# A change to a kernel

A Trainium2 kernel in raw Bass. Each change is traced through the code before it is run; then its result is given, and at the end why.

## The inputs

From the reference program:

~~~python
D_MODEL = 2048
BATCH = 1
SEQ = 256
DEPTH = 1
EPS = 1e-6
SSD_WIDTH = D_MODEL // 2
SSD_HEAD_DIM = 64
SSD_HEADS = SSD_WIDTH // SSD_HEAD_DIM
SSD_GROUPS = 2
SSD_STATE = 128
SSD_CONV = 4
SSD_CHUNK = 128
ATT_WIDTH = D_MODEL - SSD_WIDTH
ATT_HEAD_DIM = 128
ATT_HEADS = ATT_WIDTH // ATT_HEAD_DIM
ATT_KV_HEADS = 4
IDX_HEADS = 16
IDX_HEAD_DIM = 64
IDX_TOPK_MAX = 256
Q_BLOCK = 128
D_FF = 4 * D_MODEL
MIX_WIDTH = SSD_WIDTH + ATT_WIDTH
DT_COL_SCALE = 0.1
N_Z = SSD_WIDTH
N_BC = SSD_GROUPS * SSD_STATE
CONV_CH = SSD_WIDTH + 2 * N_BC
N_DT = SSD_HEADS
N_Q = ATT_HEADS * ATT_HEAD_DIM
N_KV = ATT_KV_HEADS * ATT_HEAD_DIM
N_QI = IDX_HEADS * IDX_HEAD_DIM
N_KI = IDX_HEAD_DIM
N_WI = IDX_HEADS
IN_SIZES = (N_Z, CONV_CH, N_DT, N_Q, N_KV, N_KV, N_QI, N_KI, N_WI)
IN_WIDTH = N_Z + CONV_CH + N_DT + N_Q + 2 * N_KV + N_QI + N_KI + N_WI
N_MIXERS = 4
FOX_HEADS = 16
FOX_HEAD_DIM = D_MODEL // FOX_HEADS
LRU_WIDTH = 2688
LRU_BLOCKS = 16
CONV_WIDTH = 4
LRU_C = 8.0
def setup_inputs(seed=0):
    out = dict(first_inputs(seed))
    for name, value in second_inputs(seed + 1).items():
        if name != "x":
            out[name + "_2"] = value
    return out
def setup_inputs(seed=0):
    import zlib
    import numpy as np
    out = dict(_drawn_inputs(seed))
    spreads = {}
    factors = {'conv_b': 6.945,
     'g_ssd': 12.521,
     'g_q': 8.0,
     'g_k': 8.0,
     'g_kidx': 4.6,
     'g_mlp': 3.274,
     'fox_b_f_2': 24.48,
     'norm_g_2': 8.0}
    for name, (base, spread) in spreads.items():
        noise = np.random.default_rng([zlib.crc32(name.encode()), seed]).standard_normal(out[name].shape)
        drawn = base * np.exp(spread * noise) if base else spread * noise
        out[name] = __import__('jax').numpy.asarray(drawn.astype(out[name].dtype))
    for name, factor in factors.items():
        out[name] = (out[name] * factor).astype(out[name].dtype)
    return out
~~~

## The kernel

This version passes the check below. Parts that the changes do not touch are left out, as marked.

~~~python
from contextlib import ExitStack
import concourse.bass as bass
from concourse import mybir
P = 128
TOK = 256
NT = TOK // P
D = 2048
KT = D // P
EPS = 1e-6
NEG = -1e30
SSD_W, HEADS_S, HD_S, GROUPS, STATE, TAPS = 1024, 16, 64, 2, 128, 4
HPG = HEADS_S // GROUPS
# ... lines 13 to 28 left out
F = 4 * D
HALF = F // 2
UP = HALF // 512
DOWN = D // 512
HT = HALF // P
# ... lines 34 to 37 left out
PAIR = 2 * 512
SLOTS = HALF // (2 * P)
# ... lines 40 to 52 left out
def hybrid_then_fox(nc, x, g_mix, w_in, conv_w, conv_b, dt_bias, a_log, d_skip, g_ssd, g_q, g_k,
                    g_kidx, w_out, g_mlp, w_up, w_down, norm_g, mlp_w1, mlp_w2, fox_w_in, fox_b_f,
                    fox_w_out, out):
    ctx = ExitStack()
    with ctx:
        def sem(name):
            return ctx.enter_context(nc.semaphore(name))
# ... lines 60 to 82 left out
        T = {}
# ... lines 84 to 121 left out
        arena = lined_up(region(arena, [("raw", slots, F32)], [("wl", slots, F32R)]))
        raw, wl = T["raw"], T["wl"]
# ... lines 124 to 155 left out
        region(at, [("NPf", [P, KT, 2 * HEADS_F], F32R), ("NRf", [P, KT, HEADS_F], F32)])
        low = region(at, [("FV", [P, NT, D], F32), ("PTf", [P, HEADS_F, 3 * P], F32)])
        region(low, [("Lf", [P, 2, 3 * P], F32),
                    ("FS", [P, 10, NT * HEADS_F], F32), ("FB", [P, HEADS_F], F32),
                    ("CT", [HEADS_F, TOK], F32),
                    ("BT", [P, 8, 3 * P], F32), ("Uf", [P, P], F32), ("ONE", [P, P], F32),
                    ("FST", [P, 16], F32), ("RCf", [P, TOK], F32)],
               [("FTT", [2 * HEADS_F, TOK], F32)])
        SM, VB, PR, PC, SQS, DTS, FMm, Um, Vm, MK = (T[n] for n in "SM VB PR PC SQS DTS FMm Um Vm MK".split())
        CB, BM, Y, XD, E, GS, XC, PTm, XDD, ST = (T[n] for n in "CB BM Y XD E GS XC PTm XDD ST".split())
        GR = T["GR"]
        U, Q, K, Z, QI, R, QT, KTt, KI2, KIT = (T[n] for n in "U Q K Z QI R QT KTt KI2 KIT".split())
        SC, WK, GT, EQ, CS, M8, Lm, V = (T[n] for n in "SC WK GT EQ CS M8 Lm V".split())
        HB, FQ, hh, hl, RB, FK, G1, FV, PTf = (T[n] for n in "HB FQ hh hl RB FK G1 FV PTf".split())
        Lf, FS, FB, CT, BT, Uf, ONE = (T[n] for n in "Lf FS FB CT BT Uf ONE".split())
        kept_x = nc.dram_tensor("kept_x", (TOK, D), F32).ap().rearrange("(t p) n -> p t n", p=P)
        sums = nc.dram_tensor("key_sums", (HEADS_F, TOK), F32).ap()
        FST, G = T["FST"], T["G"]
        narrow = {0: (T["NHm"], T["NRm"], T["NLm"]), 2: (T["NPf"][:, :, 0:HEADS_F], T["NRf"], T["NPf"][:, :, HEADS_F:])}
        NPf = T["NPf"]
        SMT, FTT = T["SMT"], T["FTT"]
        RCm, RCf = T["RCm"], T["RCf"]
        bank = [ctx.enter_context(nc.psum_tensor(f"bank{i}", [P, 512], F32)) for i in range(8)]
        acc = [[bank[0], bank[1]], [bank[2], bank[3]]]
        side = bank[4:8]
        raw_landed = [sem(f"raw_landed{i}") for i in range(4)]
        hi_ready = sem("hi_ready")
        lo_ready = sem("lo_ready")
        chunk_used = sem("chunk_used")
        acc_freed = [[sem(f"acc_freed{p}{b}") for b in range(2)] for p in range(2)]
        side_full = [sem(f"side_full{i}") for i in range(4)]
        side_free = [sem(f"side_free{i}") for i in range(4)]
        x_landed = [sem(f"x_landed{i}") for i in range(8)]
        g_landed = sem("g_landed")
        narrow_landed = sem("narrow_landed")
        narrow_high = sem("narrow_high")
        narrow_low = sem("narrow_low")
        g1_landed = sem("g1_landed")
        vec_landed = sem("vec_landed")
        gs_landed = sem("gs_landed")
        fb_landed = sem("fb_landed")
        sums_stored = sem("sums_stored")
        bias_landed = sem("bias_landed")
        bias_ready = sem("bias_ready")
        x_kept = sem("x_kept")
        x_back = sem("x_back")
        comb_part = sem("comb_part")
        comb_sums = sem("comb_sums")
        comb_high = sem("comb_high")
        comb_low = sem("comb_low")
        mixed_right = sem("mixed_right")
        mixed_part = sem("mixed_part")
        mixed_sums = sem("mixed_sums")
        mixed_high = sem("mixed_high")
        mixed_low = sem("mixed_low")
        pair_part = sem("pair_part")
        pair_side = sem("pair_side")
        pair_early = sem("pair_early")
        consts_ready = sem("consts_ready")
        pool_order = sem("pool_order")
        dve_order = sem("dve_order")
        act_order = sem("act_order")
        sum_ready = sem("sum_ready")
        ssq_ready = sem("ssq_ready")
        var_ready = sem("var_ready")
        std_ready = sem("std_ready")
        gmix_landed = sem("gmix_landed")
        gains_ready = sem("gains_ready")
        piece_landed = [sem(f"piece_landed{k}") for k in range(KT)]
        piece_high = sem("piece_high")
        opening_low = sem("opening_low")
        piece_low = sem("piece_low")
        xh_ready = sem("xh_ready")
        part_ready = sem("part_ready")
        sq_ready = sem("sq_ready")
        hh_ready = sem("hh_ready")
        hl_ready = sem("hl_ready")
        out_stored = sem("out_stored")
        x_final = sem("x_final")
        tail_tokens = sem("tail_tokens")
        tail_summed = sem("tail_summed")
        tail_squared = sem("tail_squared")
        tail_mean = sem("tail_mean")
        tail_root = sem("tail_root")
        tail_inverse = sem("tail_inverse")
        norm_tokens = sem("norm_tokens")
        norm_squared = sem("norm_squared")
        norm_mean = sem("norm_mean")
        norm_root = sem("norm_root")
        norm_inverse = sem("norm_inverse")
        norm_summed = sem("norm_summed")
        norm_low = sem("norm_low")
        step = {n: sem(n) for n in (
            "ki_var", "ki_std", "ki_rows", "scores_used",
            "qk_var", "qk_std", "qk_normed", "logits_ready", "exp_ready", "probs_ready",
            "oh_ready", "norm_turned", "norm_high", "norm_half", "fqk_part", "fqk_ready", "conv_start", "conv_done", "silu_done",
            "dt_a", "dt_b", "adt_ready", "decay_in", "m_ready",
            "st_ready", "z_gated", "y_ready", "yss_ready", "y_var", "y_std",
            "yn_ready", "skip_ready", "fl_ready", "f_a", "f_b", "lf_ready", "rs_ready", "hb_gained")}
        block = ctx.enter_context(nc.Block())
        WIN = [("qi", C_QI), ("qi", C_QI + 512),
# ... lines 257 to 265 left out
        B_WOUT, O_WOUT = B_WIN + len(WIN), O_WIN + len(WIN)
        B_M1, O_M1 = B_WOUT + DOWN, O_WOUT + DOWN
        B_HALF = UP + 2 * DOWN
        def up_acc(half, n):
            return 2 * n - (1 if half == 0 and n else 0)
        O_DOWN = [up_acc(half, UP) for half in range(2)]
        O_HALF = O_DOWN[0] + DOWN
        B_FOX, O_FOX = B_M1 + 2 * B_HALF, O_M1 + O_HALF + O_DOWN[1] + DOWN
        def fox_acc(n):
            return O_FOX + (2 * n - (1 if n else 0) if n <= 8 else 7 + n)
        B_FOUT, O_FOUT = B_FOX + len(FOX), fox_acc(len(FOX))
        B_M2, O_M2 = B_FOUT + DOWN, O_FOUT + DOWN
        B_END = B_M2 + 2 * B_HALF
        narrow_chunks = ({B_WIN + n for n, (kind, _) in enumerate(WIN) if kind in TFORM}
                         | {B_FOX, B_M1, B_M2})
        wide_chunks = ({B_FOX + n for n, (kind, _) in enumerate(FOX) if n and kind in TFORM}
                       | {b0 + half * B_HALF + n for b0 in (B_M1, B_M2) for half in range(2) for n in range(UP)}
                       - narrow_chunks)
        PHASES = {b: (1, 1) for b in narrow_chunks}
        PHASES.update((b, (3, 0)) for b in wide_chunks)
        for b0 in (B_M1, B_M2):
            for half in range(2):
                first = b0 + half * B_HALF + (half == 0)
                lead, rest = ((3, 2), (3, 0)) if half else ((1, 3), (1, 0))
                PHASES.update((b, rest) for b in wide_chunks if first <= b < first + UP)
                PHASES[first, 0] = lead
        def slot(buffer, b, j):
            high, low = PHASES.get((b, j), PHASES.get(b, (0, 0)))
            at = j * SLOT + ASIDE * (high if buffer is wh else low)
            return buffer[:, at:at + 4 * 512].rearrange("p (k n) -> p k n", n=512)
# ... lines 296 to 299 left out
        MIX_AT = {4: ["params"], 7: [("narrow", 0)], 8: [("narrow_rows", 0), ("rbc", 0)], 10: ["ki"],
                  11: [("score", 0), ("score", 1)],
                  12: [("cum", 0), ("cum", 1), ("score", 2), ("score", 3)],
                  17: [("seg", 0, 0), ("seg", 0, 1)], 18: [("seg", 0, 2), ("seg", 0, 3)],
                  25: [("xst", 0), ("xst", 1)], 26: [("xst", 2), ("xst", 3)], 27: [("xst", 4), "cb"],
                  30: [("diag", 0, 0), ("diag", 0, 1)],
                  32: [("state", 0), ("state", 1), ("seg", 1, 0), ("seg", 1, 1)],
                  33: [("seg", 1, 2), ("seg", 1, 3)],
                  34: [("qkt", n) for n in range(3)], 35: [("qkt", n) for n in range(3, 6)],
                  36: [("diag", 1, 0), ("diag", 1, 1)],
                  37: [("off", 0), ("off", 1), ("S", 0, 0), ("S", 0, 1)], 38: [("S", 0, 2), ("S", 0, 3)],
                  39: [("S", 0, 4), ("S", 0, 5)], 40: [("PT", 0, 0), ("PT", 0, 1), ("S", 0, 6), ("S", 0, 7)],
                  41: [("PT", 0, 2), ("PT", 0, 3)],
                  43: [("PT", 0, 4), ("PT", 0, 5)], 44: [("yt", 0), ("yt", 1)],
                  45: [("yt", 2), ("yt", 3), ("PT", 0, 6), ("PT", 0, 7)] + [("O", 0, n) for n in range(4)],
                  46: [("O", 0, n) for n in range(4, 8)]}
        for g in range(4, 12, 2):
            MIX_AT[11 + g // 2] = [("score", g), ("score", g + 1)]
        FOX_S, FOX_PT = 15, 18
        FOX_O = {h: min(37 + h, 47) for h in range(12)}
        FOX_AT = {n: [] for n in range(50)}
        FOX_AT[3].append(("rbc", 2))
        FOX_AT[7].append(("narrow", 2))
        FOX_AT[8].append(("narrow_rows", 2))
        FOX_AT[10].append("fcum")
        for h in range(HEADS_F):
            FOX_AT[FOX_S + 2 * h].append(("S", 1, h))
            FOX_AT[FOX_PT + 2 * h - (h >= 12)].append(("PT", 1, h))
        for h in range(HEADS_F):
            FOX_AT[FOX_O.get(h, 48 if h < 14 else 49)].append(("O", 1, h))
        use("gmix")
        for n in range(8):
            use(("xt", 0, n))
        for n in sorted(MIX_AT):
            for u in MIX_AT[n]:
                use(u)
        for m in (1, 2):
            for n in range(8):
                use(("xt", m, n))
        for n in sorted(FOX_AT):
            for u in FOX_AT[n]:
                use(u)
        for n in range(8):
            use(("xt", 3, n))
        def summed_unit(m, half, i):
            return SUMMED * (m // 3) + half * len(UNITS[0]) + i
        def mixed_unit(m, half, c, i):
            return MIXED * (m // 3) + 2 * half * len(UNITS[0]) + c * len(UNITS[half]) + i
        def units(half, c):
            return SECOND if half and c else UNITS[half]
        def parts(m, half, c):
            return PARTS * (m // 3) + 11 * half + 6 * c
        def mixes(m, half, i):
            if half:
                return [tuple(T[n + str(i % 2)][:, q, :] for n in ("TS", "TH", "TL")) for q in range(3)]
            at = "bx"[m // 3]
            blocks = [tuple(T[n + at][:, q, :] for n in ("TS", "TH", "TL")) for q in range(2)]
            return blocks + [tuple(T[n][:, :] for n in ("RS", "RH", "RL"))]
        def combos(m, half, i):
            at = "bx"[m // 3]
            high, low = "g" if i < 2 or (half, i) == (0, 2) else at, "g" if i < 2 else at
            cs, ch, cl = (T[f"{n}{half}{i}"] for n in ("CS" + low, "CH" + high, "CL" + low))
            parts = [(cs[:, :, :], ch[:, :, :], cl[:, :, :])]
            if kept(half, i) == 3:
                tile = 2 * UNITS[half][i]
                parts.append((T["hh_hl"][:, HT + tile, P:], hh[:, tile, P:], hl[:, tile, P:]))
            return parts
        def combo(m, half, i, q):
            parts = combos(m, half, i)
            if len(parts) == 2 and q == 2:
                return parts[1]
            return tuple(z[:, q - (len(parts) == 2 and q > 2), :] for z in parts[0])
        def left(half, tile, k):
            i = UNITS[half].index(tile // 2) if tile // 2 in UNITS[half] else None
            return P if k == 0 and i is not None and kept(half, i) == 3 else TOK
        def after_slot(b, s):
            return 4 * b + s + 1
        def score_heads(g):
            t, per, n = (0, 4, g) if g < 4 else (1, 2, g - 4)
            return t, per, [n % 2 + 2 * (per * (n // 2) + i) for i in range(per)]
        def ahead(part, b, n):
            if n > (4 if b == 0 else 2):
                part(b + n // 4, n % 4)
        def side_bank(name):
            return side[uses[name][0]]
        def wait_full(eng, name):
            b, n = uses[name]
            eng.wait_ge(side_full[b], n + 1)
        def wait_emptied(eng, name):
            b, n = uses[name]
            eng.wait_ge(side_free[b], n + 1)
        def wait_free(eng, name):
            b, n = uses[name]
            if n:
                eng.wait_ge(side_free[b], n)
        def full(ins, name):
            ins.then_inc(side_full[uses[name][0]], 1)
        def free(ins, name):
            ins.then_inc(side_free[uses[name][0]], 1)
# ... lines 399 to 405 left out
        def _(sp):
            def chunk(w, b, j, k0, col):
# ... lines 408 to 410 left out
                sp.dma_start(slot(raw, b, j), src).then_inc(raw_landed[j], 16)
# ... lines 412 to 414 left out
            def half_panels(w, b, col, kept={}):
                for j in range(4):
                    sp.wait_ge(chunk_used, 4 * b + j - 3)
                    c, r = col + 256 * (j // 2), 8 * P * (j % 2)
                    sp.dma_start(slot(raw, b, j).rearrange("p a (c n) -> p (a c) n", n=256),
                                 w[r:r + 8 * P, c:c + 256].rearrange("(k p) n -> p k n", p=P))\
                      .then_inc(raw_landed[j], 16)
# ... lines 422 to 428 left out
            def mlp(w_a, w_b, b0, last_gain=None):
                for half in range(2):
                    b = b0 + half * B_HALF
                    if half == 0:
                        panel(w_a, b, 0, half * HALF)
                    else:
                        half_panels(w_a, b, half * HALF)
                    for n in range(1, UP):
                        kept = {1: {1: 0, 3: 1}, 2: {1: 2, 3: 3}} if half == 0 and last_gain is not None else {}
                        half_panels(w_a, b + n, half * HALF + 512 * n, kept.get(n, {}))
                    for c in range(2):
                        for i in range(SLOTS):
                            bi, j = b + UP + 4 * c + i // 4, i % 4
                            sp.wait_ge(chunk_used, 4 * bi + j - 3)
                            r = half * HALF + 2 * P * i
                            sp.dma_start(slot(raw, bi, j).rearrange("p (k c) n -> p k (c n)", k=2),
                                         w_b[r:r + 2 * P, PAIR * c:PAIR * c + PAIR].rearrange("(k p) n -> p k n", p=P))\
                              .then_inc(raw_landed[j], 16)
# ... lines 447 to 458 left out
            for k in range(KT):
                sp.dma_start(slot(raw, B_WIN, k // 4)[:, k % 4, :], w_in[0][k * P:(k + 1) * P, C_QI:C_QI + 512])\
# ... lines 461 to 471 left out
            mlp(w_up[0], w_down[0], B_M1)
# ... lines 473 to 477 left out
                if n == 0:
                    narrow_weights(fox_w_in[0], narrow[2][1], 3 * D, HEADS_F, 0)
            for n in range(DOWN):
                panel(fox_w_out[0], B_FOUT + n, 0, 512 * n)
                if n == 0:
                    sp.dma_start(G1[:, :], norm_g[0, 1].unsqueeze(0).broadcast_to([P, D])).then_inc(g1_landed, 16)
            mlp(mlp_w1[0], mlp_w2[0], B_M2, norm_g[0, 3])
            for t in range(NT):
                for q in range(4):
                    cols = slice(512 * q, 512 * q + 512)
                    sp.wait_ge(x_final, 4 * t + q + 1)
                    sp.dma_start(out[0, t * P:(t + 1) * P, cols], X[:, t, cols]).then_inc(out_stored, 16)
            sp.wait_ge(out_stored, 128)
        def landed(b, j):
            return 16 * b
        def split(b, j):
            return 4 * b + j - 3
        @block.gpsimd
        def _(pool):
            def causal(t):
                pool.memset(t[:, :], 0.0).then_inc(pool_order, 1)
            def causal_select(t):
                for c in (0, 2 * P):
                    last = pool.affine_select(out=t[:, c:c + P], in_=t[:, c:c + P], compare_op=ALU.is_ge,
                                              fill=NEG, base=0, pattern=[[-1, P]], channel_multiplier=1)
                return last
            pool.memset(ident[:, :], 0.0).then_inc(pool_order, 1)
            causal(FMm)
            pool.memset(U[:, :, 0:TAPS - 1], 0.0).then_inc(pool_order, 1)
            pool.memset(Um[:, :], 1.0).then_inc(pool_order, 1)
            pool.memset(Vm[:, :], 1.0).then_inc(pool_order, 1)
            pool.wait_ge(pool_order, 5)
            pool.affine_select(out=ident[:, :], in_=ident[:, :], compare_op=ALU.not_equal, fill=1.0, base=0,
                               pattern=[[-1, P]], channel_multiplier=1).then_inc(consts_ready, 1)
            causal_select(FMm).then_inc(consts_ready, 1)
            pool.affine_select(out=Um[:, :], in_=Um[:, :], compare_op=ALU.is_ge, fill=0.0, base=0,
                               pattern=[[1, P]], channel_multiplier=-1)
            pool.affine_select(out=Vm[:, :], in_=Vm[:, :], compare_op=ALU.is_gt, fill=0.0, base=0,
                               pattern=[[-1, P]], channel_multiplier=1).then_inc(consts_ready, 1)
            pool.dma_start(PR[0:48, :], conv_w[0].rearrange("j (i p) -> (j i) p", p=P)).then_inc(vec_landed, 16)
            pool.dma_start(PR[48:60, :], conv_b[0].rearrange("(i p) -> i p", p=P)).then_inc(vec_landed, 16)
            pool.dma_start(PR[60:61, :], g_q[0:1]).then_inc(vec_landed, 16)
            pool.dma_start(PR[61:62, :], g_k[0:1]).then_inc(vec_landed, 16)
            for i, v in enumerate((g_mlp[0], norm_g[0, 0], norm_g[0, 2])):
                pool.dma_start(PR[PARAMS + KT * i:PARAMS + KT * (i + 1), :], v.rearrange("(k p) -> k p", p=P))\
                    .then_inc(vec_landed, 16)
            for c, n, v in ((0, 16, dt_bias), (16, 16, a_log), (32, 16, d_skip), (48, 64, g_kidx)):
# ... lines 525 to 530 stand in the diff
            pool.wait_ge(pool_order, 7)
            pool.affine_select(out=Uf[:, :], in_=Uf[:, :], compare_op=ALU.is_ge, fill=0.0, base=0,
                               pattern=[[1, P]], channel_multiplier=-1).then_inc(consts_ready, 1)
            pool.dma_start(FB[:, :], fox_b_f[0].unsqueeze(0).broadcast_to([P, HEADS_F])).then_inc(fb_landed, 16)
            pool.wait_ge(fb_landed, 16)
            wait_emptied(pool, "fcum")
            pool.dma_start(sums, CT[:, :]).then_inc(sums_stored, 16)
            pool.wait_ge(sums_stored, 16)
            for g in range(4):
                if g > 1:
                    pool.wait_ge(step["logits_ready"], HEADS_A + 4 * (g - 1))
                at = slice(4 * g % 8, 4 * g % 8 + 4)
                for c, w in ((0, P), (P, 2 * P)):
                    pool.dma_start(BT[:, at, c:c + w],
                                   sums[4 * g:4 * g + 4, 0:w].unsqueeze(0).broadcast_to([P, 4, w]))\
                        .then_inc(bias_landed, 16)
                pool.wait_ge(bias_landed, 32 * (g + 1))
                for h in range(4 * g, 4 * g + 4):
                    for c in (0, 2 * P):
                        blk = BT[:, h % 8, c:c + P]
# ... lines 551 to 556 stand in the diff
            def after(ins):
                order[0] += 1
                ins.then_inc(act_order, 1)
                act.wait_ge(act_order, order[0])
            def hi(b, j):
                act.wait_ge(raw_landed[j], landed(b, j))
                act.activation(slot(wh, b, j), slot(raw, b, j), ACT.Copy).then_inc(hi_ready, 1)
            def std(name_in, n_in, name_out, dst, src):
                act.wait_ge(name_in, n_in)
                act.activation(dst, src, ACT.Sqrt).then_inc(name_out, 1)
            def take_quarter(m, q):
                if m == 1:
                    act.wait_ge(chunk_used, 4 * (B_WOUT + DOWN - 1) + q + 1)
                for n in (2 * q, 2 * q + 1):
                    take_pair(m, n)
            def take_pair(m, n):
                wait_full(act, ("xt", m, n))
                for i in range(2):
                    k = 2 * n + i
                    ins = act.activation(XH[:, k, :], side_bank(("xt", m, n))[:, i * TOK:(i + 1) * TOK], ACT.Copy,
                                         scale=gT[:, m * KT + k:m * KT + k + 1])
                ins.then_inc(xh_ready, 1)
            def take_token(n, t):
                tokens = slice(t * P, (t + 1) * P)
                for i in range(2):
                    k = 2 * n + i
                    ins = act.activation(XH[:, k, tokens],
                                         side_bank(("xt", 3, n))[:, i * TOK + t * P:i * TOK + (t + 1) * P], ACT.Copy,
                                         scale=gT[:, 3 * KT + k:3 * KT + k + 1])
                ins.then_inc(xh_ready if t else step["norm_high"], 1)
            def root(m, n):
                std(var_ready, n, std_ready, rstd[:, m, :], rstd[:, m, :])
            def late_norm(m, b):
                hi(b, 0)
                if m == 2:
                    squares(1, 2)
                take_quarter(m, 2)
                hi(b, 1)
                squares(m - 1, 3)
                hi(b, 2)
                take_quarter(m, 3)
            def square_sums(which, q, src):
                act.wait_ge(ssq_ready, 4 * which + q + 1)
                after(act.activation(junk[:, :], src[0], ACT.Square, accum_out=ssq[:, 0, q:q + 1]))
                act.activation(junk[:, :], src[1], ACT.Square, accum_out=ssq[:, 1, q:q + 1]).then_inc(ssq_ready, 1)
            def squares(which, q):
                if which == 2:
                    act.wait_ge(chunk_used, 4 * (B_FOUT + q) + 4)
                    square_sums(which, q, [acc[(O_FOUT + q) % 2][t][:, :] for t in range(NT)])
                else:
                    act.wait_ge(sum_ready, 4 * (which - which // 3) + q + 1)
                    src = HB if which == 4 else X
                    square_sums(which, q, [src[:, t, 512 * q:512 * q + 512] for t in range(NT)])
            def attn_exp(a, h, L, st):
                act.wait_ge(step["logits_ready"], a * HEADS_A + h + 1)
                s0 = 4 * (h % 4)
                for t in range(NT):
                    ins = act.activation(L[:, h % L.shape[1], ctr(t)], L[:, h % L.shape[1], ctr(t)], ACT.Exp,
                                         bias=st[:, s0 + t:s0 + t + 1], accum_out=st[:, s0 + 2 + t:s0 + 3 + t])
                ins.then_inc(step["exp_ready"], 1)
            def attn_pt(a, h, PT):
                wait_full(act, ("PT", a, h))
                free(act.activation(PT[:, h, :], side_bank(("PT", a, h))[:, 0:3 * P], ACT.Copy), ("PT", a, h))
            def take(kind, o, n, b):
                if kind in ("xbc", "fq", "fk"):
                    return
                act.wait_ge(chunk_used, 4 * b + 4)
                if kind == "k":
                    act.wait_ge(step["conv_done"], 12)
                elif kind == "z" and n == 0:
                    wait_full(act, ("qkt", 5))
                src = acc[o % 2][1]
                rows_root = rstd[:, 0, 1:2]
                if kind == "qi":
                    dst, rows_root = QI[:, 4 * n + 2:4 * n + 4, :].rearrange("p f t -> p (f t)"), 1.0
                elif kind in ("k", "v"):
                    dst = {"k": K, "v": V}[kind][:, 1, :]
                elif kind in ("q", "z"):
                    dst = {"q": Q, "z": Z}[kind][:, 1, 512 * n:512 * n + 512]
                else:
                    dst, rows_root = FV[:, 1, 512 * n:512 * n + 512], rstd[:, 2, 1:2]
                if kind in ("k", "q", "z", "v", "fv"):
                    act.wait_ge(step["rs_ready"], 2 if kind == "fv" else 1)
                act.activation(dst, src[0:dst.shape[0], 0:dst.shape[1]], ACT.Copy, scale=rows_root)\
                   .then_inc(acc_freed[o % 2][1], 1)
            def mlp(b0, o0, u0, which):
                m = 3 if which == 4 else 1
                def pair_slot(b, half, c, s):
# ... lines 645 to 651 stand in the diff
                            act.activation(TH[i % 2][:, :, :], TS[i % 2][:, :, :], ACT.Copy).then_inc(mixed_high, 1)
                        else:
                            for ts, th, _ in mixes(m, half, i):
                                ins = act.activation(th, ts, ACT.Copy)
                            ins.then_inc(mixed_high, 1)
                    else:
                        hi(b + s // 4, s % 4)
                def whole(u, o, b):
                    act.wait_ge(chunk_used, 4 * b + 4)
                    for k in range(2):
                        act.wait_ge(hl_ready, 2 * u + k + 1)
                        act.activation(RB[:, k, :], acc[o % 2][k][:, :], ACT.Relu).then_inc(acc_freed[o % 2][k], 1)
                def part(u, o, b, j):
                    act.wait_ge(chunk_used, 4 * b + j + 1)
                    for k in range(2):
                        act.wait_ge(hl_ready, 2 * u + k + 1)
                        act.activation(RB[:, k, TOK:], acc[o % 2][k][:, TOK:], ACT.Copy).then_inc(part_ready, 1)
                def high(u, half, tile, wide):
                    for k in range(2):
                        act.wait_ge(sq_ready, 2 * u + k + 1)
                        f = 2 if wide else 1
                        n = TOK if wide else left(half, tile, k)
                        act.activation(hh[:, tile + f * k:tile + f * k + f, 0:n],
                                       RB[:, k, 0:f * n].rearrange("p (f t) -> p f t", f=f), ACT.Copy)\
                           .then_inc(hh_ready, 1)
                def hidden(j, half, n, b):
                    if j >= 2:
                        if half == 0 and n == 0:
                            return
                        u, e, wide, tile = up_acc(half, n), 1, False, 4 * n
                    else:
                        n, b = n - 1, b - 1
                        if n < 0:
                            return
                        u, e, wide, tile = up_acc(half, n + 1) - 1, 3, half == 0 and n == 0, 4 * n + 2
                        if wide:
                            tile = 4 * n
                    o, u = o0 + half * O_HALF + u, u0 + half * U_HALF[0] + u
                    if j % 2:
                        high(u, half, tile, wide)
                        if tile // 2 - 1 in UNITS[half]:
                            i = UNITS[half].index(tile // 2 - 1)
                            act.wait_ge(comb_sums, summed_unit(m, half, i) + 1)
                            for cs, ch, _ in combos(m, half, i):
                                ins = act.activation(ch, cs, ACT.Copy)
                            ins.then_inc(comb_high, 1)
                    elif wide:
# ... lines 699 to 701 left out
                for half in range(2):
                    b = b0 + half * B_HALF
                    if half:
                        act.wait_ge(pair_part, parts(m, 0, 1) + 5)
                    for n in range(UP):
# ... lines 707 to 713 left out
                    for c in range(2):
                        bp = b + UP + 4 * c
                        for s in range(SLOTS):
                            pair_slot(bp, half, c, s)
                            if c == 0 and s < 2:
                                hidden(s, half, UP, b + UP)
                            if s == units(half, c)[-1] + 2:
                                act.wait_ge(chunk_used, after_slot(bp, units(half, c)[-1]))
# ... lines 722 to 730 left out
                    if half == 0:
                        hi(b + UP + 8, 0)
                        hi(b + UP + 8, 1)
            def piece(k):
                act.wait_ge(piece_landed[k], 16)
                h, w = (slot(z, B_WIN, k // 4)[:, k % 4, :] for z in (wh, raw))
# ... lines 737 to 965 left out
            late_norm(1, B_M1)
            mlp(B_M1, O_M1, 0, 1)
# ... lines 968 to 995 left out
            hi(B_M2, 0)
# ... lines 997 to 1012 left out
            hi(B_M2, 1)
            hi(B_M2, 2)
            take_quarter(3, 1)
            hi(B_M2, 3)
            take_quarter(3, 2)
            take_quarter(3, 3)
            mlp(B_M2, O_M2, U_HALF[1], 4)
# ... lines 1020 to 1028 left out
        def _(dve):
# ... lines 1030 to 1034 left out
            def lo(b, j):
                dve.wait_ge(hi_ready, split(b, j))
                dve.tensor_tensor(slot(wl, b, j), slot(raw, b, j), slot(wh, b, j).bitcast(F32), ALU.subtract)\
# ... lines 1038 to 1182 left out
            def mlp(b0, o0, u0, dst, m):
# ... lines 1184 to 1215 left out
                        if n < 0:
                            return
                        u, wide = up_acc(half, n + 1) - 1, half == 0 and n == 0
                        tile = 4 * n if wide else 4 * n + 2
                    o, u = o0 + half * O_HALF + u, u0 + half * U_HALF[0] + u
                    mixed = tile // 2 - 1 in UNITS[half]
                    if j % 2:
                        low(u, half, tile, wide)
                        if mixed:
                            combos_low(half, UNITS[half].index(tile // 2 - 1))
                    else:
                        if mixed:
                            i = UNITS[half].index(tile // 2 - 1)
                            combos_sums(half, i, u - 1)
                            dve.wait_ge(comb_sums, summed_unit(m, half, i) + 1)
                        square(u, o, wide)
                def combos_sums(half, i, u):
                    s0, s1, s2, s3 = (combo(m, half, i, q)[0] for q in range(4))
                    a11, a21, a12, a22 = (RB[:, k, t * P:(t + 1) * P] for k in range(2) for t in range(2))
                    n = summed_unit(m, half, i)
                    if m == 3 and i >= 2:
                        dve.wait_ge(x_kept, 64)
                        dve.wait_ge(ssq_ready, 17)
                    if half:
                        dve.wait_ge(chunk_used, 4 * (b0 + B_HALF))
                    dve.wait_ge(sq_ready, 2 * u + 2)
                    dve.tensor_tensor(s0, a22, a21, ALU.subtract).then_inc(comb_part, 1)
                    dve.tensor_tensor(s2, a21, a11, ALU.subtract)
                    dve.wait_ge(comb_part, 2 * n + 1)
                    dve.tensor_tensor(s1, a11, s0, ALU.add).then_inc(comb_part, 1)
                    dve.wait_ge(comb_part, 2 * n + 2)
                    dve.tensor_tensor(s3, a12, s1, ALU.subtract).then_inc(comb_sums, 1)
                def combos_low(half, i):
                    dve.wait_ge(comb_high, summed_unit(m, half, i) + 1)
                    for cs, ch, cl in combos(m, half, i):
                        ins = dve.tensor_tensor(cl, cs, ch.bitcast(F32), ALU.subtract)
                    ins.then_inc(comb_low, 1)
                def pair_slot(b, half, c, s):
                    j = s % 4
                    if s not in units(half, c):
                        lo(b + s // 4, j)
                        return
                    i = UNITS[half].index(s)
                    n = mixed_unit(m, half, c, i)
                    w = [slot(raw, b + s // 4, j)[:, q, :] for q in range(4)]
                    back = 2 if half else 1
# ... lines 1262 to 1269 stand in the diff
                    dve.tensor_tensor(t2, t1, w[2], ALU.add).then_inc(mixed_sums, 1)
                    dve.wait_ge(mixed_sums, n + 1)
                    lo(b + s // 4, j)
                    dve.wait_ge(mixed_high, n + 1)
                    if half:
                        at = i % 2
                        dve.tensor_tensor(TL[at][:, :, :], TS[at][:, :, :], TH[at][:, :, :].bitcast(F32), ALU.subtract)\
                           .then_inc(mixed_low, 1)
                    else:
                        for ts, th, tl in mixes(m, half, i):
                            ins = dve.tensor_tensor(tl, ts, th.bitcast(F32), ALU.subtract)
                        ins.then_inc(mixed_low, 1)
                def add(t, c, src, first=False):
                    d = dst[:, t, 512 * c:512 * c + 512]
                    if first:
                        return dve.tensor_scalar(d, src, scale[:, t:t + 1], None, ALU.mult)
                    return dve.scalar_tensor_tensor(out=d, in0=src, scalar=scale[:, t:t + 1], in1=d,
                                                    op0=ALU.mult, op1=ALU.add)
                def products(b, half, c, o):
                    r0, r1 = RB[:, 0, :], RB[:, 1, :]
                    first = m == 3 and half == 0
                    if c:
                        q6, q7, p5 = side[1], side[2], side[3]
                        freed = [(pair_side, 8 * (m // 3) + 4 * half + i + 1) for i in range(4)]
                    else:
                        q6, q7, p5 = acc[o % 2][1], acc[(o + 1) % 2][0], acc[(o + 1) % 2][1]
                        freed = [(acc_freed[(o + i // 2) % 2][i % 2], (o + i // 2) // 2 + 1) for i in range(4)]
                    dve.wait_ge(chunk_used, after_slot(b, units(half, c)[-1]))
                    n, c = parts(m, half, c), 2 * c
                    dve.wait_ge(*freed[0])
                    dve.tensor_tensor(r1, q6[:, :], r0, ALU.subtract).then_inc(freed[1][0], 1)
                    add(0, c, r0, first).then_inc(pair_part, 1)
                    dve.wait_ge(*freed[1])
                    dve.wait_ge(pair_part, n + 1)
                    dve.tensor_tensor(r0, r1, p5[:, :], ALU.subtract).then_inc(pair_part, 1)
                    dve.wait_ge(pair_part, n + 2)
                    add(0, c + 1, r0, first).then_inc(pair_part, 1)
                    dve.tensor_tensor(r1, r1, q7[:, :], ALU.add).then_inc(freed[2][0], 1)
                    dve.wait_ge(*freed[2])
                    dve.wait_ge(pair_part, n + 3)
                    dve.tensor_tensor(r0, r1, p5[:, :], ALU.subtract).then_inc(freed[3][0], 1)
                    dve.wait_ge(*freed[3])
                    add(1, c + 1, r0, first).then_inc(pair_part, 1)
                def direct(b, half):
                    n = parts(m, half, 0)
                    dve.wait_ge(chunk_used, 4 * (b + 4))
# ... lines 1316 to 1340 left out
                for half in range(2):
                    b, od = b0 + half * B_HALF, o0 + half * O_HALF + O_DOWN[half]
                    for n in range(UP):
# ... lines 1344 to 1347 left out
                    for c in range(2):
                        bp = b + UP + 4 * c
                        for s in range(SLOTS):
                            pair_slot(bp, half, c, s)
                            if c == 0 and s < 2:
                                hidden(s, half, UP)
                            if half == 0 and c == 0 and m == 3 and s == 7:
                                inverse_square(3, 17)
                            if c and s == 1:
                                direct(b + UP, half)
                            if s == units(half, c)[-1] + 2:
# ... lines 1359 to 1363 left out
                    if half == 0:
                        lo(b + UP + 8, 0)
                        direct_first(od + 2, 0)
                        lo(b + UP + 8, 1)
                        direct_second(b + UP + 4, od + 2)
# ... lines 1369 to 1417 left out
            def step_sizes():
                T = DTS
# ... lines 1420 to 1632 left out
            def fox_logs():
                narrow_rows(2)
                dve.wait_ge(fb_landed, 16)
                T = FS
# ... lines 1637 to 1684 left out
            def piece(k):
                dve.wait_ge(piece_high, k + 1)
                h, l, w = (slot(z, B_WIN, k // 4)[:, k % 4, :] for z in (wh, wl, raw))
# ... lines 1688 to 1736 left out
            late_norm(1, B_M1, O_WOUT + 3)
            for k in range(2):
                dve.memset(RB[:, k, :], 0.0).then_inc(hl_ready, 1)
            mlp(B_M1, O_M1, 0, X, 1)
# ... lines 1741 to 1855 left out
            lo(B_M2, 0)
# ... lines 1857 to 1869 left out
            lo(B_M2, 1)
            low_quarter(3, 1)
            fox_added(2, 1)
            lo(B_M2, 2)
            fox_added(3, 1)
            low_quarter(3, 2)
            lo(B_M2, 3)
            low_quarter(3, 3)
            mlp(B_M2, O_M2, U_HALF[1], HB, 3)
        @block.tensor
        def _(pe):
# ... lines 1881 to 1885 left out
            def rows(b, j, o_par, first, last, k0, h=XH, l=XL, tokens=range(NT), used=chunk_used):
                pe.wait_ge(lo_ready, split(b, j))
                for kk in range(4):
                    for t in tokens:
                        o = acc[o_par][t][:, :]
                        sh, sl = (z[:, k0 + kk, t * P:(t + 1) * P] for z in (h, l))
                        mh, ml = (slot(z, b, j)[:, kk, :] for z in (wh, wl))
# ... lines 1893 to 1902 left out
            def half_cols(b, o):
                for j in range(4):
# ... lines 1905 to 1908 left out
                    for kk in range(8):
                        k = 8 * e + kk
                        at = 256 * (kk % 2)
                        for f in range(2):
                            bk = acc[x % 2][f]
                            sh, sl = (slot(z, b, j)[:, kk // 2, at + f * P:at + (f + 1) * P] for z in (wh, wl))
# ... lines 1915 to 1920 left out
            def k_tile(b, j, kk, o_par, first, last, k):
                for f in range(4):
                    o = acc[o_par][f // 2][:, TOK * (f % 2):TOK * (f % 2 + 1)]
                    sh, sl = (slot(z, b, j)[:, kk, f * P:(f + 1) * P] for z in (wh, wl))
# ... lines 1925 to 2013 left out
            def panel(form, b, o, plan={}, slot=0):
                acc_wait(o)
                for j in range(4):
# ... lines 2017 to 2020 left out
                    side_work(plan, slot + j)
# ... lines 2022 to 2025 left out
            def eight(b, s, banks, early=None):
# ... lines 2027 to 2031 left out
                for n, (k, t, c) in enumerate(order):
                    a = [z[:, 2 * s + k, t * P:(t + 1) * P] for z in (hh, hl)]
                    mm = three(banks[2 * t + c], a, [slot(z, b + s // 4, j)[:, 2 * k + c, :] for z in (wh, wl)],
# ... lines 2035 to 2038 left out
            def seven(m, b, half, c, s, banks, sums):
                j, i = s % 4, UNITS[half].index(s)
                n, first, last = summed_unit(m, half, i), i == 0, s == units(half, c)[-1]
                w11, w_right, w21, w22 = ([slot(z, b + s // 4, j)[:, q, :] for z in (wh, wl)] for q in range(4))
# ... lines 2043 to 2057 left out
            def mlp(m, b0, o0, u0):
                for half in range(2):
                    b, o, u = b0 + half * B_HALF, o0 + half * O_HALF, u0 + half * U_HALF[0]
                    for n in range(UP):
# ... lines 2062 to 2069 left out
                    for c in range(2):
                        bp = b + UP + 4 * c
# ... lines 2072 to 2075 left out
                        for s in range(SLOTS):
# ... lines 2077 to 2085 left out
                            if s in units(half, c):
# ... lines 2087 to 2093 left out
            def last_slots(m, b, banks):
                def blocks(s, t, c):
                    for k in range(2):
                        a = [z[:, 2 * s + k, t * P:(t + 1) * P] for z in (hh, hl)]
                        mm = three(banks[2 * t + c], a, [slot(z, b + s // 4, s % 4)[:, 2 * k + c, :] for z in (wh, wl)],
# ... lines 2099 to 2302 left out
            mlp(1, B_M1, O_M1, 0)
# ... lines 2304 to 2330 left out
            mlp(3, B_M2, O_M2, U_HALF[1])
_INS = ['x', 'g_mix', 'w_in', 'conv_w', 'conv_b', 'dt_bias', 'a_log', 'd_skip', 'g_ssd', 'g_q', 'g_k', 'g_kidx',
        'w_out', 'g_mlp', 'w_up', 'w_down', 'norm_g_2', 'mlp_w1_2', 'mlp_w2_2', 'fox_w_in_2', 'fox_b_f_2',
# ... lines 2334 to 2348 left out
~~~

## The check

Each version is built for the chip and then run in the instruction-level simulator with its race detector on. The run must end, and the outputs must be finite and agree with the reference within bounds. A version can fail by a data race, a semaphore race, a deadlock, NaN or inf, wrong values, a read of memory that it has not written, or a refusal by the build. The simulator fills memory that was never written with NaN and refuses most reads of bytes that still belong to an earlier tile.

## Change 1, to the kernel above

~~~diff
--- before.py
+++ after.py
@@ -525,6 +525,17 @@
                 pool.dma_start(VB[:, c:c + n], v[0].unsqueeze(0).broadcast_to([P, n])).then_inc(vec_landed, 16)
             wait_full(pool, ("diag", 1, 1))
             pool.dma_start(GS[:, :], g_ssd[0].unsqueeze(0).broadcast_to([P, SSD_W])).then_inc(gs_landed, 16)
+            def right_sums(w_b, b0):
+                for half in range(2):
+                    for c in range(2):
+                        b = b0 + half * B_HALF + UP + 4 * c
+                        for s in units(half, c):
+                            j, r = s % 4, half * HALF + 2 * P * s + P
+                            pool.wait_ge(raw_landed[j], landed(b + s // 4, j))
+                            pool.dma_start(slot(raw, b + s // 4, j)[:, 1, :],
+                                           w_b[r:r + P, PAIR * c + 512:PAIR * c + PAIR], accum_op=ALU.add)\
+                                .then_inc(mixed_right, 16)
+            right_sums(w_down[0], B_M1)
             pool.wait_ge(chunk_used, 4 * B_FOX)
             pool.memset(Uf[:, :], 1.0).then_inc(pool_order, 1)
             pool.memset(ONE[:, :], 1.0).then_inc(pool_order, 1)
@@ -551,6 +562,7 @@
                         ins = pool.affine_select(out=blk, in_=blk, compare_op=ALU.is_ge,
                                                  fill=NEG, base=0, pattern=[[-1, P]], channel_multiplier=1)
                     ins.then_inc(bias_ready, 1)
+            right_sums(mlp_w2[0], B_M2)
         @block.scalar
         def _(act):
             order = [0]
@@ -645,7 +657,7 @@
                     if s in units(half, c):
                         i = UNITS[half].index(s)
                         n = mixed_unit(m, half, c, i)
-                        act.wait_ge(mixed_right, n + 1)
+                        act.wait_ge(mixed_right, 16 * (n + 1))
                         hi(b + s // 4, s % 4)
                         act.wait_ge(mixed_sums, n + 1)
                         if half:
@@ -1262,8 +1274,7 @@
                     dve.wait_ge(raw_landed[j], landed(b + s // 4, j))
                     dve.wait_ge(chunk_used, after_slot(b, UNITS[half][i - back]) if i >= back else 4 * b)
                     (t0, _, _), (t1, _, _), (t2, _, _) = mixes(m, half, i)
-                    dve.tensor_tensor(w[1], w[1], w[3], ALU.add).then_inc(mixed_right, 1)
-                    dve.wait_ge(mixed_right, n + 1)
+                    dve.wait_ge(mixed_right, 16 * (n + 1))
                     dve.tensor_tensor(t1, w[0], w[1], ALU.add).then_inc(mixed_part, 1)
                     dve.wait_ge(mixed_part, n + 1)
                     dve.tensor_tensor(t0, t1, w[3], ALU.subtract)
~~~

### Trace

1. Hunks in order.
 - Pool gains `right_sums(w_b, b0)`, called for `w_down[0]` at `B_M1`. It accumulates by DMA from DRAM into `slot(raw, …)[:, 1, :]`, waits on `raw_landed[j]` and increments `mixed_right` by 16.
 - Pool gets a second call, for `mlp_w2[0]` at `B_M2`, after the bias groups.
 - ScalarE's wait becomes `mixed_right >= 16 * (n + 1)`.
 - VectorE loses `w[1] += w[3]` with its increment of 1, and waits for `16 * (n + 1)`.

2. Is the right DRAM block added? Sync loads slot i from rows `r = half * HALF + 2 * P * i`, columns `PAIR*c` to `PAIR*c+PAIR`, through `"p (k c) n -> p k (c n)"` with k=2. So q = 2k + column half: q=1 is the first 128 rows with the right 512 columns, and q=3 is the next 128 rows with the same columns. Pool reads rows from `half*HALF + 2*P*s + P` for 128 rows, columns `PAIR*c+512` to `PAIR*c+1024`. For half 0, c 0, s 0 that is rows 128 to 255, columns 512 to 1023, which is w[3]. For half 1, c 1, s 6 it is rows 4096+1536+128 = 5760 on, columns 1536 to 2047, again w[3] of that slot. Sync pairs `w_down[0]` with `B_M1` and `mlp_w2[0]` with `B_M2`, as Pool does. The value is right.

3. Is the chunk index right? HALF = 4096, so SLOTS = 16, UP = 8, DOWN = 4 and B_HALF = 16. Sync uses `bi = b + UP + 4*c + i//4`, `j = i % 4`; Pool uses the same `b + s // 4` and `s % 4`. Down chunks are not in `narrow_chunks` or `wide_chunks`, whose MLP members run over `range(UP)`, so their phase is (0, 0) and all parties name the same bytes.

4. Is the operand legal? The Trainium skill's DMA page ties per-element accumulate to SWDGE, which is Pool. Both sides are [128, 512]. `raw` is F32; the DRAM weight is loaded into it by plain Sync DMAs, which cannot cast, so the dtype matches. The destination names each element once, with partitions on dim 0. This closes.

5. Can the accumulate meet another access of w[1]? Before it, `pool.wait_ge(raw_landed[j], landed(...))` waits for 16·b, the completion of that chunk's load on slot j. The next load into slot j waits for `chunk_used >= 4*(b+1)+j-3 = 4b+j+1`, so at most one load per j is in flight and 16·b has one meaning. After it, ScalarE's `hi` and VectorE's `t1 = w[0] + w[1]` both stand behind `mixed_right`; VectorE's `lo` stands later still. w[3] in SBUF is only read. The bytes are ordered provided the `mixed_right` wait really means that this particular DMA has ended.

6. Do the totals agree? The old code incremented once per visited unit and waited for n+1 with `n = mixed_unit(...)`. Pool visits half, c, `units(half, c)` in the same order, first for M1 and then M2, so 16(n+1) is the total after unit n. First unit: 16; a middle one, n=5: 96. No increment of 1 is left. Totals agree.

7. Can Pool block? Its preceding wait is on ("diag", 1, 1), a mixer product used before `B_M1`. The following wait, `chunk_used >= 4 * B_FOX`, comes after M1's last chunk. The second call follows the four bias groups, which belong to attention before `B_M2`. Inside `right_sums` each wait needs a load that depends on PE's use of earlier slots, whose accumulates Pool has already issued. No cycle appears.

8. Does `mixed_right >= 16 * (n + 1)` mean that DMA n ended? Pool's loop has only a wait on `raw_landed` between two `dma_start` calls; it never waits for the accumulate it issued. Suppose units at slots s and s' with s' - s of 1 to 3. Sync issues slot s' once `chunk_used` has passed slot s'-4, which precedes s. So both loads may land while PE is before s, and Pool then issues accumulates n and n+1 back to back, both incrementing `mixed_right`.

9. The Trainium skill's DMA page says that every engine posts its own +1, that nothing orders engines against each other, and that two DMAs in flight on one semaphore let a wait pass before the earlier one has landed. With n=0: 12 posts of DMA 0 and 4 of DMA 1 make 16, and `dve.tensor_tensor(t1, w[0], w[1], ALU.add)` reads a w[1] still being accumulated. Issue order on Pool's queue does not repair that.

10. Are units ever closer than four slots? If they were at least four apart, the load of s' would wait for PE's use of s, which depends on `mixed_right` of n, and only one DMA would be in flight. `UNITS` and `SECOND` are left out. The printed code speaks to spacing: `back = 2 if half else 1`, with a wait on `after_slot(b, UNITS[half][i - back])`, and half 1 alternates `TS[i % 2]`. At a spacing of four, `raw_landed` for s' would already imply that the previous unit is used, so neither the alternate buffer nor the wait would have work to do. Two sets of mixed tiles make sense only if neighbouring units overlap inside the ring of four raw slots. Close spacing is therefore strongly indicated, though not printed.

11. Do other DMA streams here rely on one shared counter at intermediate values? `raw_landed`, `x_landed` and `piece_landed` are arrays, one per slot or piece. `bias_landed` takes 32 per group, but Pool waits for `32 * (g + 1)` before issuing the next group. `out_stored` is waited for only at its full 128. So `mixed_right` is a new pattern: several outstanding DMAs, with an intermediate threshold for each.

12. Weighing. Addresses, operands, counts and progress all close. What stays open is the single `mixed_right` shared by accumulates that Pool may issue together: increments of DMA n+1 can meet the wait meant for DMA n. The detector should meet this at the first close pair of units in `B_M1`'s down projection, as a wait that different increments can satisfy; a data race on w[1] is the same fault seen from the bytes. The forecast is a semaphore race, with doubt left for the unprinted unit spacing.

Verdict before the run: it fails with a semaphore race (chance of passing: 23 in 100).

### Result

The version failed with a semaphore race.

~~~text
SemaphoreRace: Pool (I-1044) increments semaphore 144:mixed_right from 16 to 32 and is not ordered after Activation (I-1989)'s wait for it >= 16, which can be met by Pool (I-1042) (incremented it to 16) and also by this update: on hardware the wait may pass after either.
~~~

## Trying a fix

Steps 8 and 9 found this fault. Pool's I-1042 and I-1044 are successive accumulates, raising `mixed_right` to 16 and 32; Activation's I-1989 is ScalarE's wait for 16. Pool must wait for each accumulate's full count before it issues the next one.

~~~diff
--- before.py
+++ after.py
@@ -526,5 +526,5 @@
             wait_full(pool, ("diag", 1, 1))
             pool.dma_start(GS[:, :], g_ssd[0].unsqueeze(0).broadcast_to([P, SSD_W])).then_inc(gs_landed, 16)
-            def right_sums(w_b, b0):
+            def right_sums(w_b, b0, m):
                 for half in range(2):
                     for c in range(2):
@@ -536,5 +536,7 @@
                                            w_b[r:r + P, PAIR * c + 512:PAIR * c + PAIR], accum_op=ALU.add)\
                                 .then_inc(mixed_right, 16)
-            right_sums(w_down[0], B_M1)
+                            n = mixed_unit(m, half, c, UNITS[half].index(s))
+                            pool.wait_ge(mixed_right, 16 * (n + 1))
+            right_sums(w_down[0], B_M1, 1)
             pool.wait_ge(chunk_used, 4 * B_FOX)
             pool.memset(Uf[:, :], 1.0).then_inc(pool_order, 1)
@@ -563,5 +565,5 @@
                                                  fill=NEG, base=0, pattern=[[-1, P]], channel_multiplier=1)
                     ins.then_inc(bias_ready, 1)
-            right_sums(mlp_w2[0], B_M2)
+            right_sums(mlp_w2[0], B_M2, 3)
         @block.scalar
         def _(act):
~~~

Each later increment is now ordered after those that every earlier wait counted, so the waits of ScalarE and VectorE each have one meaning. Pool waits only for its own issued DMA, which adds no cycle. The count uses the consumers' `mixed_unit`, with m of 1 and 3 as they have. The remaining risk is a left-out line that makes the numbering uneven, or a second fault behind the first; both look small. Chance of passing: 88 in 100.

The patched version passed the check.

The run confirms that Pool's wait after each accumulate removes the race; the patched version was not run on a chip. "Pool must wait for each accumulate's full count" is too strong: one semaphore per raw slot, counted per slot, should also separate them. The patch adds more order than needed and gives up overlap between accumulates of different slots. Addition by DMA stays.

## Why change 1 failed

By the Trainium skill's DMA page, DMAs in flight together need separate semaphores where an intermediate count is awaited. An increment that a wait did not count is safe when ordered after that wait or after the counted increments. Before the change VectorE did the sum itself and waited for each increment before its next one. On a chip, the mixed posts could let `w[1]` be read half summed; that is not run.

The trace in hindsight. Steps 8 and 9 decided it, and the message bears them out. Step 6's matching totals were true but did not protect the wait. Step 10 rested on the unprinted `UNITS`, inferring close spacing from `back` and `TS[i % 2]`; the result shows the first two accumulates unordered by the first wait, which agrees with a spacing under four slots. Step 7's freedom from deadlock leaned partly on left-out lines; the failing run stopped early, but the patched version, with the same Pool order and one more wait per accumulate, ran to the end.

To carry over. When several DMAs raise one semaphore and a wait counts only the earlier ones, check that each later DMA is ordered after that wait or after the increments that it counts. Where it is ordered after neither, the wait can be met by the wrong increments even when the totals agree.
